# A change to a kernel

A Trainium2 kernel in raw Bass. Each change is traced through the code before it is run; then its result is given, and at the end why.

## The inputs

From the reference program:

~~~python
D_MODEL = 1024
BATCH = 1
SEQ = 256
DEPTH = 1
DEC_BATCH = 8
DEC_SEQ = 4
PAST_LEN = 1024
PAGE_SIZE = 128
NSA_HEADS = 8
NSA_KV_HEADS = 2
NSA_HEAD_DIM = 64
NSA_GROUP = NSA_HEADS // NSA_KV_HEADS
CMP_STRIDE = 16
CMP_BLOCK = 2 * CMP_STRIDE
CMP_HIDDEN = 256
SLC_BLOCK = 64
SLC_TOPK = 16
WINDOW = 512
NSA_QBLOCK = 64
SEL_FORCED = 1.0e4
ROPE_THETA = 10000.0
NSA_Q_W = NSA_HEADS * NSA_HEAD_DIM
NSA_KV_W = NSA_KV_HEADS * NSA_HEAD_DIM
HG_HEADS = 4
HG_DK = 128
HG_DV = 128
HG_CHUNK = 64
HG_W = HG_HEADS * HG_DK
HG_VW = HG_HEADS * HG_DV
N_EXPERTS = 32
TOP_K = 4
D_FF = D_MODEL
SWIGLU_LIMIT = 7.0
SWIGLU_ALPHA = 1.702
MOE_BLOCK = 256
LN_EPS = 1e-5
RMS_EPS = 1e-6
DN_ALPHA = (2 * DEPTH) ** 0.25
DN_BETA = (8 * DEPTH) ** -0.25
SPLITS = (NSA_Q_W, 6 * NSA_KV_W, 3 * NSA_HEADS, HG_W, HG_W, HG_VW, HG_VW, D_MODEL, D_MODEL)
D_IN = sum(SPLITS)
kernel_name = "nsa_hgrn2_gated_merge_moe_decoder_step"
~~~

## The kernel

This version passes the check below. Parts that the changes do not touch are left out, as marked.

~~~python
import math
from contextlib import ExitStack
import numpy as np
import concourse.bass as bass
from concourse import mybir
F32 = mybir.dt.float32
I32 = mybir.dt.int32
ALU = mybir.AluOpType
ACT = mybir.ActivationFunctionType
AXX = mybir.AxisListType.X
P = 128
D = 1024
# ... lines 13 to 39 left out
DF = D
# ... lines 41 to 44 left out
C_Q, C_KV, C_HQ, C_HF, C_HI, C_HG, C_GA, C_GB = 0, 512, 1304, 1816, 2328, 2840, 3352, 4376
# ... lines 46 to 48 left out
PREV_ACT = [sum(4 * qt for qt, _ in ITS[:n]) for n in range(len(ITS) + 1)]
PT_BLOCKS = [[(br, kb) for br in range(2) for kb in range(qt + 1)] + [None] for qt, _ in ITS]
PT_BEFORE = [sum(len(b) for b in PT_BLOCKS[:n]) for n in range(len(ITS) + 1)]
# ... lines 52 to 55 left out
def level_tiles_before(n, first=0):
    return sum(LEVEL_TILES[first:n])
def constant_parts():
# ... lines 59 to 71 left out
    new = []
    for s in range(2):
        tok, b = s * 16 + r // 8, (s * 16 + r // 8) // DT
        k = np.arange(NS)
        new.append(np.where((k[None, :] // DT == b[:, None]) & (k[None, :] <= tok[:, None]), 0.0, NEG))
    parts["new_mask"] = np.concatenate(new, 1)
# ... lines 78 to 95 left out
    pos = np.concatenate([np.arange(SEQ), PAST + np.tile(np.arange(DT), DB)]).astype(np.float32)
    ang = (pos[:, None] * inv[None, :]).astype(np.float32).astype(np.float64)
    cos, sin = np.cos(ang), np.sin(ang)
    for name, tab in (("cos_row", cos), ("sin_row", sin)):
        pad = np.zeros((3 * P, half))
        pad[:NT] = tab
        parts[name] = pad.reshape(3, P, half).transpose(1, 0, 2).reshape(P, 3 * half)
    d = i % DH % half
    parts["cos_T"] = cos[:, d].T
    parts["sin_T"] = sin[:, d].T * np.where(i % DH < half, -1.0, 1.0)[:, None]
    partner = i // DH * DH + (i % DH + half) % DH
    parts["swap"] = (i[:, None] == partner[None, :])
    last = ["causal", "cmp_mask", "cmp_any", "new_mask", "win_mask", "heads1", "heads2", "carry", "own_batch",
            "block_no", "same_group"] + [f"level{lv}" for lv in LEVELS[1:]] + ["cos_row", "sin_row", "cos_T", "sin_T", "swap"]
    names = [k for k in parts if k not in last] + last
    return {k: np.asarray(parts[k], np.float32) for k in names}
PARTS = constant_parts()
CONST_AT, CONST_N = {}, 0
for _name, _part in PARTS.items():
    CONST_AT[_name] = (CONST_N, CONST_N + _part.shape[1])
    CONST_N += _part.shape[1]
BLOCKS = [("kv", C_KV, 512, False), ("kv", C_KV + 512, KVW - 512, False), ("q", C_Q, 512, True),
          ("hf", C_HF, 512, True), ("hq", C_HQ, 512, True), ("hi", C_HI, 512, False),
          ("hg", C_HG, 512, False)]
NW = 3
def projection_groups():
    out = []
    for j, (kind, _, _, turned) in enumerate(BLOCKS):
        out += [(kind, j, n) for n in range(4 if turned else 3)]
        if kind == "hf":
            out += [("rot", j, n) for n in range(4)]
        if kind == "hq":
            out += [("kT", j, n) for n in range(2)]
    return out
GROUPS = projection_groups()
ON_DVE = ("q", "hi", "rot", "kT")
J_Q = [b[0] for b in BLOCKS].index("q")
NB = 5
LEVEL_AFTER = [GROUPS.index(("hi", 5, 0)), GROUPS.index(("hg", 6, 0)), GROUPS.index(("hg", 6, 2))]
NF = 2 * KD
FILL_BANK = [4, 6, 4, 4, 4, 4, 4, 4, 6, 5, 6, 5, 6, 5, 6, 5]
FILL_AFTER = {2: 1, 3: 3, 4: 4, 5: 5, 6: 6, 7: 7, 10: 9, 12: 11, 14: 13}
# ... lines 138 to 144 stand in the diff
        self.engine, self.semaphore, self.count, self.values = engine, semaphore, 0, {}
    def next(self, name):
        self.count += 1
        self.values.setdefault(name, []).append(self.count)
        return self.semaphore
    def wait(self, name, n):
        self.engine.wait_ge(self.semaphore, self.values[name][n - 1])
    def chain(self, name, start):
        def step(instruction, n=1):
            instruction.then_inc(self.next(name), 1)
            self.engine.wait_ge(self.semaphore, self.count)
        return step
def trunk_kernel(nc, ins, outs):
    with ExitStack() as ctx:
        ctx.enter_context(nc.allow_non_contiguous_dma(reason="small parameter tables"))
        def sb(name, shape, dt=F32):
            return ctx.enter_context(nc.sbuf_tensor(name, shape, dt))
        def sem(name):
            return ctx.enter_context(nc.semaphore(name))
        psum = [ctx.enter_context(nc.psum_tensor(f"bank{b}", [P, 512], F32)) for b in range(8)]
        gate_scratch = nc.dram_tensor("gate_scratch", [3, NS * G * HG], F32, kind="Internal").ap()
        const = sb("const", [P, CONST_N])
        def C(name, rows=P):
            a, b = CONST_AT[name]
            return const[0:rows, a:b]
        ident = C("ident")
        big = sb("big", [P, 24576])
        def part(t, at, shape):
            n = math.prod(shape)
            v = t[:, at:at + n]
            if len(shape) == 1:
                return v
            names = "abcdef"[:len(shape)]
            sizes = {k: m for k, m in zip(names[1:], shape[1:])}
            return v.rearrange(f"p ({' '.join(names)}) -> p {' '.join(names)}", **sizes)
        w_slot = [part(big, 4096 * s, [KD, 512]) for s in range(NW)]
        x_rows = part(big, 20480, [3, D])
        w1 = part(big, 12288, [2, LP, HID])
        pages = [part(big, at, [4, 2, 2, GD]) for at in (20480, 22528, 8192)]
        XT = part(big, 0, [2, 8, 2, XP])
        XS = part(big, 10240, [8, XP])
        odd_sum = part(big, 7620, [XP])
# ... lines 187 to 262 left out
        ring_gu, ring_dn = ring_views([2, 2 * DF]), ring_views([4, D])
# ... lines 264 to 294 left out
        pgT = part(gates, 512, [3, P])
        g_lim, u_lim, sg, act_rows = (part(gates, 896 + 512 * n, [512]) for n in range(4))
        act_T = part(gates, 2944, [4, P])
        ye = part(gates, 3456, [512])
        pick_rows = part(small, 0, [3, 2, CAP])
        pg = part(work, 6 * D, [2, 3, 2, CAP])
        bias = part(kv_all, 0, [DF])
        x_loaded, const_loaded = sem("x_loaded"), sem("const_loaded")
        w_loaded = [sem(f"w_loaded{s}") for s in range(NW)]
        small_loaded = sem("small_loaded")
        ids_loaded = sem("ids_loaded")
        dve_own = sem("dve_own")
        x_turned, x_copied = sem("x_turned"), sem("x_copied")
        proj_done = sem("proj_done")
        bank_free = [sem(f"bank_free{b}") for b in range(NB)]
        kv_ready, stored = sem("kv_ready"), sem("stored")
        lb_step, f_ready, logf_ready = sem("lb_step"), sem("f_ready"), sem("logf_ready")
        diff_ready, decay_abs, decay_ready = sem("diff_ready"), sem("decay_abs"), sem("decay_ready")
        qf_ready, kf_ready = sem("qf_ready"), sem("kf_ready")
        level_done, level_masked, level_added = sem("level_done"), sem("level_masked"), sem("level_added")
        gates_ready = sem("gates_ready")
        page_loaded = [sem(f"page_loaded{s}") for s in range(3)]
        xt_act, xt_dve, xt_turned = sem("xt_act"), sem("xt_dve"), sem("xt_turned")
        codes_done, codes_copied = sem("codes_done"), sem("codes_copied")
        hid_done, gelu_done, c_done, c_copied = sem("hid_done"), sem("gelu_done"), sem("c_done"), sem("c_copied")
        wsum_ready, sum_ready, hid_made = sem("wsum_ready"), sem("sum_ready"), sem("hid_made")
        pairs_loaded = sem("pairs_loaded")
        cmp_rows_stored, states_stored = sem("cmp_rows_stored"), sem("states_stored")
        rows_loaded = [sem(f"rows_loaded{s}") for s in range(2)]
        q_own_ready, small_scores = sem("q_own_ready"), sem("small_scores")
        cc_step = sem("cc_step")
        key_turned, key_copied, scores_done = sem("key_turned"), sem("key_copied"), sem("scores_done")
        key_taken = sem("key_taken")
        rows_step, rows_act, neg_ready, exp_done = sem("rows_step"), sem("rows_act"), sem("neg_ready"), sem("exp_done")
        st_turned, st_copied, spv_done = sem("st_turned"), sem("st_copied"), sem("spv_done")
        snsa_copied = sem("snsa_copied")
        wout_loaded, wo_loaded, x_again, pool_rows_loaded = sem("wout_loaded"), sem("wo_loaded"), sem("x_again"), sem("pool_rows_loaded")
        ab_done, mix_ready, wo_done = sem("ab_done"), sem("mix_ready"), sem("wo_done")
        h_clear, wo_copied, y_stored, ln_rms = sem("h_clear"), sem("wo_copied"), sem("y_stored"), sem("ln_rms")
        h_ready = sem("h_ready")
        params_loaded, hT_turned, hT_copied, logits_done = sem("params_loaded"), sem("hT_turned"), sem("hT_copied"), sem("logits_done")
        ex_ready, select_ready, place_done, place_ready = sem("ex_ready"), sem("select_ready"), sem("place_done"), sem("place_ready")
# ... lines 337 to 342 stand in the diff
        gathered, pg_turned, xe_copied, pgT_copied = sem("gathered"), sem("pg_turned"), sem("xe_copied"), sem("pgT_copied")
        g_done, g_ready, u_ready, sg_ready = sem("g_done"), sem("g_ready"), sem("u_ready"), sem("sg_ready")
        gs_ready, act_ready = sem("gs_ready"), sem("act_ready")
        act_turned, act_copied, ye_copied = sem("act_turned"), sem("act_copied"), sem("ye_copied")
        comb_done, y_added = sem("comb_done"), sem("y_added")
        ln_var, negtop_ready, y_ready = sem("ln_var"), sem("negtop_ready"), sem("y_ready")
        eb_ready, kd_diff, scales_ready = sem("eb_ready"), sem("kd_diff"), sem("scales_ready")
        S0_loaded, khat_turned, khat_ready = sem("S0_loaded"), sem("khat_turned"), sem("khat_ready")
        gain_done, state_step, inter_done, qe_ready = sem("gain_done"), sem("state_step"), sem("inter_done"), sem("qe_ready")
        own_ready, sgain_done, sstate_step, sdecayed = sem("own_ready"), sem("sgain_done"), sem("sstate_step"), sem("sdecayed")
        o_done, o_copied, ms_ready, rms_ready = sem("o_done"), sem("o_copied"), sem("ms_ready"), sem("rms_ready")
        o_ready = sem("o_ready")
        hgo_turned, hgo_copied = sem("hgo_turned"), sem("hgo_copied")
        ps_done, ps_step, ps_act, pmax_ready = sem("ps_done"), sem("ps_step"), sem("ps_act"), sem("pmax_ready")
        pexp_done, pp_ready = sem("pexp_done"), sem("pp_ready")
        pt_turned, pt_copied, pv_done, nsa_copied = sem("pt_turned"), sem("pt_copied"), sem("pv_done"), sem("nsa_copied")
        state_p_stored = sem("state_p_stored")
        pcs_step = sem("pcs_step")
        fill_done, fill_copied = sem("fill_done"), sem("fill_copied")
        win_loaded = sem("win_loaded")
        gscratch, so_copied = sem("gscratch"), sem("so_copied")
        r_ready, route_made, route_sent = snsa_copied, rows_step, small_scores
        norm_made, scale_ready, quarter_ready, quarter_done = wo_copied, h_clear, select_ready, place_done
        forerun = {"pe": [(s_, 1) for s_ in (pg_turned, act_turned)] + [(piece_free, PIECES)],
                   "act": [(s_, 1) for s_ in (sg_ready, act_copied)],
                   "dve": [(s_, 1) for s_ in (u_ready, gs_ready, act_ready)] + [(y_added, 5)]}
        def start_counts(eng, name):
            for s_, n in forerun[name]:
                eng.sem_inc(s_, n)
        block = ctx.enter_context(nc.Block())
        NG = len(GROUPS)
        def first_group(j):
            return min(n for n, g in enumerate(GROUPS) if g[1] >= j)
        def evacuated(eng, g):
            eng.wait_ge(bank_free[g % NB], g // NB + 1)
        def bank_clear(eng, b):
            evacuated(eng, max(g for g in range(NG) if g % NB == b))
        last_of = {}
        for n_, g_ in enumerate(GROUPS):
            last_of.setdefault(g_[0], []).append(n_)
        def copy_turned(copy, u, b3, v, l, g, turns):
            t0 = (g * CMP_SETS[u][1] + b3) * (CS // 2)
# ... lines 385 to 396 left out
        UNITS_BEFORE = [2 + sum(4 * nb for _, nb in CMP_SETS[:u]) for u in range(4)]
        units = [[(b3, v, l) for v in range(2) for b3 in range(CMP_SETS[u][1]) for l in range(2)] for u in range(3)]
        def plane_turned(u, v, b3=None):
            nb = CMP_SETS[u][1]
            return UNITS_BEFORE[u] + 2 * nb * v + 2 * (nb if b3 is None else b3 + 1)
# ... lines 402 to 412 left out
        def load_rows(eng, s, b4, loaded):
            b = 4 * s + b4
            for q in range(NPG):
                page = eng.value_load(page_ids[0:1, b * NPG + q:b * NPG + q + 1], min_val=0, max_val=NPOOL - 1)
                eng.dma_start(slc_rows[s][:, b4, q, :, :],
                              ins["cache_slc_kv"][0, bass.ds(page, 1)].rearrange("o r v g d -> (o r) v (g d)")).then_inc(loaded, 16)
# ... lines 419 to 425 left out
        def _(sp):
            sp.dma_start(const[:, 0:P], ins["consts"][:, 0:P]).then_inc(const_loaded, 16)
            sp.dma_start(x_rows[:, 0:2, :], ins["x_prompt"][0].rearrange("(t p) n -> p t n", p=P)).then_inc(x_loaded, 16)
            sp.dma_start(x_rows[0:NS, 2, :], ins["x_sample"].rearrange("b t n -> (b t) n")).then_inc(x_loaded, 16)
            def load_pages(b):
                for q in range(NPG):
                    page = sp.value_load(page_ids[0:1, CMP_ORDER[b] * NPG + q:CMP_ORDER[b] * NPG + q + 1], min_val=0, max_val=NPOOL - 1)
                    sp.dma_start(pages[b % 3][64 * (q % 2):64 * (q % 2) + 64, q // 2, :, :, :],
                                 ins["cache_cmp_kv"][0, bass.ds(page, 1)].rearrange("o (r l) v g d -> (o r) l v (g d)", l=2))\
                      .then_inc(page_loaded[b % 3], 16)
            for j, (_, c0, n, _) in enumerate(BLOCKS):
                if j >= NW:
                    sp.wait_ge(proj_done, first_group(j - NW + 1))
                w = ins["w_in"][0, :, c0:c0 + n].rearrange("(k p) n -> p k n", p=P)
                if j == 0:
                    for k in range(KD // 2):
                        sp.dma_start(w_slot[0][:, 2 * k:2 * k + 2, 0:n], w[:, 2 * k:2 * k + 2, :]).then_inc(piece_loaded[k], 16)
# ... lines 443 to 447 left out
                if j == NW + 2:
                    for v, name in enumerate(("k", "v")):
                        sp.dma_start(w1[:, v, :, :], ins[f"w_c{name}1"][0].rearrange("(a p) n -> p a n", p=P)).then_inc(wo_loaded, 16)
# ... lines 451 to 459 left out
            def load_gates(n):
                src = ins["w_in"][0, :, C_GA + 2 * P * n:C_GA + 2 * P * (n + 1)].rearrange("(k p) n -> p k n", p=P)
                if wg_at[n][1] - wg_at[n][0] == KD * P:
                    sp.dma_start(part(big, wg_at[n][0], [KD, 2 * P]), src).then_inc(w_loaded[1 + n % 2], 16)
                    return
                for half in range(2):
                    sp.dma_start(wg_slot[n][half], src[:, 4 * half:4 * half + 4, :]).then_inc(w_loaded[1 + n % 2], 16)
# ... lines 467 to 469 left out
            for b in range(DB):
                sp.dma_start(S0[:, b, :, :], ins["state_hgrn"][0, b].rearrange("h k v -> k h v")).then_inc(S0_loaded, 16)
            load_gates(1)
            def load_window(s, b4, loaded):
                sp.dma_start(win_rows[s][:, b4, :, :, :],
                             ins["cache_win_kv"][0, 4 * s + b4].rearrange("(j p) v g d -> p j v (g d)", p=P)).then_inc(loaded, 16)
# ... lines 476 to 481 left out
            sp.wait_ge(state_step, HH * 4)
            sp.wait_ge(fill_done, 3)
            load_gates(3)
            load_rows(sp, 0, 3, rows_loaded[0])
            for b4 in (2, 3, 0, 1):
                if b4 % 2 == 0:
                    sp.wait_ge(fill_done, 6 - b4)
                load_window(0, b4, win_loaded)
            sp.wait_ge(pv_done, len(ITS))
            load_gates(4)
            sp.wait_ge(fill_done, 8)
            load_gates(5)
            sp.wait_ge(state_p_stored, 16)
            load_rows(sp, 1, 2, rows_loaded[1])
            load_rows(sp, 1, 3, rows_loaded[1])
            for b4 in range(4):
                if b4 % 2 == 0:
                    sp.wait_ge(fill_done, 10 + b4)
                load_window(1, b4, rows_loaded[1] if b4 < 2 else win_loaded)
            sp.wait_ge(spv_done, 1)
            load_gates(6)
            load_gates(7)
            sp.wait_ge(spv_done, 1)
            for g in range(G):
                sp.dma_start(w_pa[g * DH:(g + 1) * DH, :, :],
                             ins["w_pa"][0, g * HG * DH:(g + 1) * HG * DH].rearrange("(h d) n -> d h n", d=DH)).then_inc(wout_loaded, 16)
            sp.dma_start(w_pb[:, :, :], ins["w_pb"][0].rearrange("(h d) n -> d h n", d=DK)).then_inc(wout_loaded, 16)
            sp.wait_ge(fill_done, NF)
            for half in range(2):
                sp.dma_start(w_o[half], ins["w_o"][0].rearrange("(k p) n -> p k n", p=P)[:, :, half * 512:(half + 1) * 512]).then_inc(wo_loaded, 16)
            sp.wait_ge(snsa_copied, 4)
            sp.wait_ge(h_clear, 1)
            sp.dma_start(h_rows[:, 0:2, :], ins["x_prompt"][0].rearrange("(t p) n -> p t n", p=P)).then_inc(x_again, 16)
            sp.dma_start(h_rows[0:NS, 2, :], ins["x_sample"].rearrange("b t n -> (b t) n")).then_inc(x_again, 16)
            for n, name in enumerate(("ln1_g", "ln1_b")):
                sp.dma_start(gb_rows[KD * n:KD * (n + 1), :], ins[name].rearrange("a (k p) -> (a k) p", p=P)).then_inc(x_again, 16)
                sp.dma_start(ln1[:, n, :], ins[name].partition_broadcast(P).rearrange("p a n -> p (a n)")).then_inc(x_again, 16)
            def load_piece(slot, e, j):
                if j < 4:
                    src, dst = ins["w_gu"][0, bass.ds(e, 1), j // 2 * 4 * P:(j // 2 + 1) * 4 * P, :], ring_gu[slot]
                    rows = slice(2 * (j % 2), 2 * (j % 2) + 2)
                else:
# ... lines 524 to 529 stand in the diff
            sp.dma_start(b_router, ins["b_router"].partition_broadcast(P).rearrange("p a n -> p (a n)")).then_inc(params_loaded, 16)
            load_piece(4, 0, 4)
            load_piece(5, 0, 5)
            sp.wait_ge(ab_done, KD)
            load_piece(0, 0, 0)
            load_piece(1, 0, 1)
            sp.wait_ge(mix_ready, KD)
            load_piece(6, 1, 0)
            sp.wait_ge(stored, 16 * N_STORED)
            sp.wait_ge(route_made, 11)
            for n in range(2):
                sp.dma_start(bias[32 + 32 * n:64 + 32 * n, :], ins["b_gu"][0, :, n * DF:(n + 1) * DF]).then_inc(params_loaded, 16)
            sp.dma_start(bias[96:128, :], ins["b_dn"][0]).then_inc(params_loaded, 16)
            def load_extra(a, n=ASIDE[0]):
                sp.dma_start(extra_gu[a], ins["w_gu"][0, n // PIECES, 4 * P:8 * P, :].rearrange("(p a) n -> p a n", p=P)[:, a, :]).then_inc(extra_loaded, 16)
            load_extra(0)
            sp.wait_ge(wo_done, 3)
            load_piece(2, 0, 2)
            sp.wait_ge(wo_done, 5)
            load_piece(3, 0, 3)
            sp.wait_ge(logits_done, 3)
            load_piece(7, 1, 1)
            sp.wait_ge(h_ready, 6)
            load_extra(1)
            FIRST = ASIDE[1] + NSLOT + 1
# ... lines 555 to 560 stand in the diff
                if n == ASIDE[0]:
                    sp.wait_ge(piece_free, n + 1 + PIECES)
                    load_extra(0, ASIDE[1])
                    load_extra(1, ASIDE[1])
# ... lines 565 to 570 stand in the diff
            more = sp.value_load(rounds_i[0:1, 1:2], min_val=0, max_val=4)
            with sp.If(more > 0):
                with sp.Fori(0, more) as r:
                    with sp.Fori(0, NE // 4 - 2) as e4:
                        load_group(r * (NE // 4) + e4, lambda n: e4 * 4 + n)
                    for e4 in (NE // 4 - 2, NE // 4 - 1):
                        load_group(r * (NE // 4) + e4, lambda n: (e4 * 4 + n) % NE)
            with sp.Fori(0, NE // 4 - 2) as e4:
                load_group(more * (NE // 4) + e4, lambda n: e4 * 4 + n)
            load_group(more * (NE // 4) + (NE // 4 - 2), lambda n: NE - 8 + n, last=True)
            sp.wait_ge(piece_free, (more * (NE // 4) + (NE // 4 - 1)) * (4 * PIECES) + (2 * NSLOT + 3 + PIECES))
            for n, name in enumerate(("ln2_g", "ln2_b")):
                sp.dma_start(ln2[n], ins[name].partition_broadcast(P).rearrange("p a n -> p (a n)")).then_inc(params_loaded, 16)
                for c in range(4):
                    sp.dma_start(ln2_q[n][NS * c:NS * (c + 1), :],
                                 ins[name][:, c * D // 4:(c + 1) * D // 4].partition_broadcast(NS).rearrange("p a n -> p (a n)"))\
                      .then_inc(params_loaded, 16)
            def store_half(t, half):
                cols = slice(half * 512, (half + 1) * 512)
                sp.dma_start(outs["y_p"][0, t * P:(t + 1) * P, cols], y_sum[:, t, cols]).then_inc(y_stored, 16)
            sp.wait_ge(y_ready, 2)
            sp.dma_start(outs["y_p"][0, 0:P, :], y_sum[:, 0, :]).then_inc(y_stored, 16)
            sp.wait_ge(y_ready, 3)
            store_half(1, 0)
            sp.wait_ge(y_ready, 4)
            sp.dma_start(outs["y_s"].rearrange("b t (c n) -> c (b t) n", c=4), y_sum[:, 2, 0:D // 4]).then_inc(y_stored, 16)
            sp.wait_ge(y_ready, 5)
            store_half(1, 1)
            sp.wait_ge(y_stored, 64)
        @block.tensor
        def _(pe):
            pe.wait_ge(const_loaded, 16)
            for _ in range(14):
                pe.matmul(psum[7][:, 0:P], ident, ident, start=True, stop=True)
            pe.wait_ge(x_loaded, 32)
            for t in range(2):
                for h in range(2):
                    for k in range(4):
                        last = pe.transpose(psum[2 * t + h][:, k * P:(k + 1) * P],
                                            x_rows[:, t, (4 * h + k) * P:(4 * h + k + 1) * P], ident)
                    last.then_inc(x_turned, 1)
            for k in range(KD):
# ... lines 613 to 615 left out
            def first_block():
                for k in range(KD):
                    if k % 2 == 0:
                        pe.wait_ge(piece_loaded[k // 2], 16)
# ... lines 620 to 639 left out
            for g, (kind, j, n) in enumerate(GROUPS):
                if g < 2:
                    continue
# ... lines 643 to 651 left out
                elif kind == "kT":
# ... lines 653 to 655 left out
                elif BLOCKS[j][3]:
# ... lines 657 to 665 left out
                else:
                    t0, m = TILES[n]
                    cols = BLOCKS[j][2]
                    if n == 2:
# ... lines 670 to 675 left out
                        if g in LEVEL_AFTER:
                            level_scores(LEVEL_AFTER.index(g))
                        continue
# ... lines 679 to 682 left out
                if g in LEVEL_AFTER:
                    level_scores(LEVEL_AFTER.index(g))
            pe.wait_ge(small_loaded, 16 * 7)
            pe.wait_ge(wo_loaded, 32)
# ... lines 687 to 711 left out
            def hidden(q, m):
# ... lines 713 to 718 left out
                elif q < 2 or (q == 2 and m == 0):
                    pe.wait_ge(hid_made, 2 * q + m)
                elif q == 2:
# ... lines 722 to 886 left out
            def gate_group(f, chunks=range(KD)):
# ... lines 888 to 890 left out
                elif f in FILL_AFTER:
# ... lines 892 to 898 left out
            def prompt_turn(it):
# ... lines 900 to 902 left out
                for i, blk in enumerate(PT_BLOCKS[it]):
# ... lines 904 to 907 left out
                    if blk is None:
                        pe.wait_ge(pcs_step, 4)
                    for n in range(4):
                        if blk is None:
# ... lines 912 to 916 left out
            def prompt_values(it):
# ... lines 918 to 920 left out
                for i, blk in enumerate(PT_BLOCKS[it]):
                    for g in range(G):
                        if blk is None:
# ... lines 924 to 927 left out
                        last = pe.matmul(psum[7][g * DH:(g + 1) * DH, 0:2 * P], v, probsT[0:keys, i, 2 * g * P:2 * (g + 1) * P],
                                         start=(i == 0), stop=(blk is None), skip_group_check=True)
# ... lines 930 to 1043 left out
            pe.wait_ge(wout_loaded, 48)
# ... lines 1045 to 1055 left out
            pe.wait_ge(wo_loaded, 64)
# ... lines 1057 to 1062 left out
            pe.wait_ge(x_again, 96)
# ... lines 1064 to 1082 left out
            def router_part(at, n):
                t0, m = TILES[LN_ORDER[at]]
                pe.wait_ge(hT_copied, TURNS.index((at, n)) + 1)
# ... lines 1086 to 1120 left out
            def gather_sample(pair, half, bank=1):
                pe.wait_ge(pick_ready, pair + 1)
                if pair is 0:
# ... lines 1124 to 1130 left out
            def gather(pair, half, bank=1, tiles=(0, 1)):
                for t in tiles:
                    if pair is 0:
                        pe.wait_ge(h_ready, 3 + 2 * t + half)
                    for c in range(4):
                        d0 = (4 * half + c) * P
                        last = pe.matmul(psum[bank][:, c * P:(c + 1) * P], h_perm[:, t, d0:d0 + P], pick_rows[:, t, :, :],
                                         start=False, stop=(t == 1), skip_group_check=True)
                if tiles[-1] == 1:
                    last.then_inc(gathered, 1)
            def combine(i, t, bank=6):
                if bank == 6 and t < 2:
                    pe.wait_ge(y_added, i * 5 + 2 * t + 5)
                for half in range(2):
                    rows = slice(half * CAP, (half + 1) * CAP)
                    if t < 2:
                        last = pe.matmul(psum[bank + half][:, :], pgT[rows, t, :], ye[rows, :], start=True, stop=True)
                    else:
                        for c in (2 * half, 2 * half + 1):
                            last = pe.matmul(psum[bank][NS * c:NS * (c + 1), 0:D // 4], pgT[rows, 2, 0:NS],
                                             ye[rows, c % 2 * (D // 4):(c % 2 + 1) * (D // 4)], start=True, stop=True,
                                             skip_group_check=True)
                last.then_inc(comb_done, 1)
            def turn_gates(pair, of):
                pe.wait_ge(pg_ready, pair + 1)
                for t in range(3):
                    last = pe.transpose(psum[0][:, t * P:(t + 1) * P], pg[:, of, t, :, :].rearrange("p a n -> p (a n)"), ident)
                last.then_inc(pg_turned, 1)
            def bring_rows(t, first=True):
                for half in range(2):
                    pe.matmul(psum[LAST_BANKS[t] + half][:, :], ident, y_sum[:, t, half * 512:(half + 1) * 512],
                              start=first, stop=False, skip_group_check=True)
            def join_rows(t, gates_of, rows_of, last, first=False):
                for half in range(2):
                    rows = slice(half * CAP, (half + 1) * CAP)
                    if t < 2:
                        i = pe.matmul(psum[LAST_BANKS[t] + half][:, :], gates_of[rows, t, :], rows_of[rows, :], start=first, stop=last,
                                      skip_group_check=True)
                    else:
                        for c in (2 * half, 2 * half + 1):
                            i = pe.matmul(psum[LAST_BANKS[2]][NS * c:NS * (c + 1), 0:D // 4], gates_of[rows, 2, 0:NS],
                                          rows_of[rows, c % 2 * (D // 4):(c % 2 + 1) * (D // 4)], start=False, stop=last,
                                          skip_group_check=True)
                if last:
                    i.then_inc(comb_done, 1)
# ... lines 1176 to 1189 stand in the diff
                pe.wait_ge(u_ready, i + 1)
                def product_gu(slot, k, n):
                    for half in range(2):
                        c0 = n * DF + half * 512
                        last = pe.matmul(psum[2 + n][half * CAP:(half + 1) * CAP, :], xe[q // 2][k // 4][:, k % 4, of * CAP:(of + 1) * CAP],
                                         weights_gu(slot, k % 2, c0), start=(k == 0), stop=(k == KD - 1), skip_group_check=True)
                    return last
                for k in range(KD - 2):
                    if final and k == 4:
                        pe.wait_ge(pgT_copied, i + 1)
                        turn_gates(pair, of)
# ... lines 1201 to 1211 stand in the diff
                pe.wait_ge(sel_ready, i + 1)
                pe.wait_ge(ye_copied, i + 1)
                for half in range(2):
                    pe.matmul(psum[5][half * CAP:(half + 1) * CAP, :], own_row[96:128, :],
                              bias[96:128, half * 512:(half + 1) * 512], start=True, stop=False, skip_group_check=True)
                for n in range(2):
                    rows = slice(32 + 32 * n, 64 + 32 * n)
                    for half in range(2):
                        pe.matmul(psum[2 + n][half * CAP:(half + 1) * CAP, :], own_row[rows, :],
                                  bias[rows, half * 512:(half + 1) * 512], start=False, stop=False, skip_group_check=True)
                if more_rows:
                    pe.wait_ge(xe_copied, i + 2)
                    gather_sample(pair + 1, of)
                slot = piece(3)
                for n, done in enumerate((g_done, piece_free)):
                    for k in (KD - 2, KD - 1):
                        last = product_gu(slot, k, n)
                    last.then_inc(done, 1)
                pe.wait_ge(pgT_copied, i + 1)
                if final:
                    join_rows(0, pgT, ye, False)
                    pe.matmul(psum[LAST_BANKS[2]][:, 0:D // 4], ident, y_sum[:, 2, 0:D // 4], start=True, stop=False, skip_group_check=True)
                else:
                    combine(i, 0)
                    if more_rows:
                        gather(pair + 1, of, tiles=(0,))
                pe.wait_ge(act_ready, i + 2)
                pe.wait_ge(act_copied, i + 1)
                for c in range(4):
                    last = pe.transpose(psum[4][:, c * P:(c + 1) * P], act_rows[:, c:512:4], ident)
                last.then_inc(act_turned, 1)
                if final:
                    join_rows(2, pgT, ye, False)
                elif more_rows:
                    gather(pair + 1, of, tiles=(1,))
                pe.wait_ge(act_copied, i + 2)
                for k in range(KD):
                    if k % 4 == 0:
                        slot = piece(4 + k // 4)
                    if k == KD - 1 and not final:
                        pe.wait_ge(y_added, i * 5 + 9)
                    for half in range(2):
# ... lines 1254 to 1259 stand in the diff
                        combine(i, 1)
                if not final:
                    combine(i, 2)
                    turn_gates(pair, of)
            for half in range(2):
                gather_sample(0, half, 1 - half)
                gather(0, half, 1 - half)
            pe.wait_ge(params_loaded, 80)
            more = more_of(pe)
            rounds = more + 1
            for q in range(4):
                expert(0, q)
            with pe.Fori(1, more * (NE // 4) + (NE // 4 - 1)) as group:
                for q in range(4):
                    expert(group, q)
            for q in range(4):
                expert(more * (NE // 4) + (NE // 4 - 1), q, closing=True)
            last_one = rounds * NE
            join_rows(1, pgT, ye, False, first=True)
            pe.wait_ge(ye_copied, last_one + 1)
            join_rows(0, pgT_last, ye_last, True)
            join_rows(2, pgT_last, ye_last, True)
            bring_rows(1, first=False)
            join_rows(1, pgT_last, ye_last, True)
            pe.wait_ge(quarter_ready, 4)
            pe.matmul(psum[0][:, 0:2], mean_of, ln_mean[:, 2, :], start=True, stop=True).then_inc(quarter_done, 1)
            pe.wait_ge(quarter_ready, 5)
            pe.matmul(psum[0][:, 8:9], mean_of, ln_sum[:, 3:4], start=True, stop=True).then_inc(quarter_done, 1)
        @block.scalar
        def _(act):
            def evacuate(which):
                for g in which:
                    kind, j, n = GROUPS[g]
                    act.wait_ge(proj_done, g + 1)
                    bank = psum[g % NB]
                    if kind == "kv" and n == 2:
                        c0, cb = BLOCKS[j][1] - C_KV, BLOCKS[j][2] // 4
                        for c in range(4):
                            i = act.activation(kv[0:NS, 2, c0 + c * cb:c0 + (c + 1) * cb], bank[32 * c:32 * c + NS, 0:cb], ACT.Copy)
                    elif kind == "kv":
                        c0, cols = BLOCKS[j][1] - C_KV, BLOCKS[j][2]
                        i = act.activation(kv[:, n, c0:c0 + cols], bank[:, 0:cols], ACT.Copy)
                    elif kind == "hg" and n == 2:
                        i = act.activation(hg[:, 2, 0:P], bank[:, 0:P], ACT.Silu)
                    elif kind == "hg":
                        i = act.activation(hg[:, n, :], bank[:, :], ACT.Silu)
                    elif kind == "hq":
# ... lines 1307 to 1315 left out
            act.dma_start(page_ids[:, :], ins["page_table"].rearrange("b q -> (b q)")[None, :]).then_inc(ids_loaded, 16)
# ... lines 1317 to 1321 left out
            for k in range(KD // 2):
                act.wait_ge(piece_loaded[k], 16)
            act.dma_start(const[:, P:CONST_N], ins["consts"][:, P:CONST_N]).then_inc(const_loaded, 16)
            for r in range(2):
                act.dma_start(lb_rows[:, r, :], ins["hg_lb_logits"][r].rearrange("(h k) -> k h", k=DK)).then_inc(small_loaded, 16)
            for v, name in enumerate(("k", "v")):
                act.dma_start(w2[:, v, :, :], ins[f"w_c{name}2"][0].rearrange("(m p) d -> p m d", p=P)).then_inc(small_loaded, 16)
                act.dma_start(pe_rows[0:LP, v, :], ins[f"pe_c{name}"][0].rearrange("(a l) d -> a (l d)", l=2)).then_inc(small_loaded, 16)
            act.dma_start(norm_w, ins["hg_norm_w"].partition_broadcast(P).rearrange("p a n -> p (a n)")).then_inc(small_loaded, 16)
# ... lines 1331 to 1414 left out
            def copy_prompt_probs(it):
                for i, blk in enumerate(PT_BLOCKS[it]):
                    keys = NCP if blk is None else P
# ... lines 1418 to 1514 left out
            def expert(group, q, closing=False):
                i = group * 4 + q
                final, more_rows = closing and q == 3, not (closing and q >= 2)
                if final:
# ... lines 1519 to 1523 left out
                act.wait_ge(piece_free, i * PIECES + PIECES)
# ... lines 1525 to 1527 left out
                act.wait_ge(piece_free, i * PIECES + 2 * PIECES)
                if final:
# ... lines 1530 to 1538 left out
            with act.Fori(0, more * (NE // 4) + (NE // 4 - 1)) as group:
                for q in range(4):
                    expert(group, q)
# ... lines 1542 to 1550 left out
        def _(pool):
            pool.wait_ge(kv_ready, 1)
            n_stored = 0
            for s, name in enumerate(("cmp", "slc", "win")):
# ... lines 1555 to 1558 left out
                if name == "win":
                    continue
                pool.dma_start(o.rearrange("a b t v g d -> (a b t) (v g d)"), kv[0:NS, 2, c0:c0 + 2 * GD]).then_inc(stored, 16)
                n_stored += 1 + (s > 0)
            pool.wait_ge(wo_loaded, 32)
# ... lines 1564 to 1569 left out
            pool.dma_start(outs["win_s"][0, :, 0:WIN - DT].rearrange("b r v g d -> b (r v g d)"),
                           ins["cache_win_kv"][0, :, DT:WIN].rearrange("b r v g d -> b (r v g d)")).then_inc(stored, 16)
# ... lines 1572 to 1594 left out
            def weigh_pair(e2, pair):
                pool.wait_ge(pick_ready, pair + 1)
                pool.wait_ge(pg_turned, pair * 2 + 1)
                for of in range(2):
                    for half in range(2):
                        last = pool.tensor_tensor(pg[:, of, :, half, :], pick_rows[:, :, of, :],
                                                  gate[:, :, bass.ds(e2 * 2 + of, 1)].broadcast_to([P, 3, CAP]), ALU.mult)
# ... lines 1602 to 1612 left out
        def _(dve):
# ... lines 1614 to 1650 left out
            def evacuate(which):
                for g in which:
# ... lines 1653 to 1657 left out
                    elif kind == "hi" and n == 2:
                        i = dve.tensor_copy(hi[:, 2, 0:P], bank[:, 0:P])
                    elif kind == "hi":
                        i = dve.tensor_copy(hi[:, n, :], bank[:, :])
                    elif kind == "kT":
# ... lines 1663 to 2091 left out
            def norm_stats(rows, t, half, bank=None):
                m = TILES[t][1]
                x = rows[0:m, t, half * 512:(half + 1) * 512] if bank is None else psum[bank + half][0:m, :]
# ... lines 2095 to 2101 left out
            def norm_apply(rows, t, at, g, b, ready, bank=None):
# ... lines 2103 to 2106 left out
                for half in range(2):
                    cols = slice(half * 512, (half + 1) * 512)
                    x = rows[0:m, t, cols]
                    dve.scalar_tensor_tensor(out=x, in0=x if bank is None else psum[bank + half][0:m, :], scalar=ln_mean[0:m, t, 0:1], in1=g[0:m, cols],
# ... lines 2111 to 2131 left out
            def residual(t, half, done):
                x = h_rows[:, t, half * 512:(half + 1) * 512]
                dve.wait_ge(wo_done, done)
                dve.scalar_tensor_tensor(out=x, in0=x, scalar=ALPHA, in1=psum[(5 + 2 * t + half) % 8][:, :], op0=ALU.mult, op1=ALU.add).then_inc(r_ready, 1)
                dve.wait_ge(r_ready, 4 + 1 + done)
# ... lines 2137 to 2163 left out
            dve.wait_ge(x_again, 96)
# ... lines 2165 to 2200 left out
            def pick_slots(pair):
                if pair is not 0:
                    dve.wait_ge(gathered, pair * 2)
                    dve.wait_ge(pg_ready, pair)
                dve.tensor_tensor(pick_rows, C("slot_of").unsqueeze(1).unsqueeze(1).broadcast_to([P, 3, 2, CAP]),
                                  (place if pair is 0 else place_all)[:, :, bass.ds(pair * 2, 2)].unsqueeze(3).broadcast_to([P, 3, 2, CAP]),
# ... lines 2207 to 2228 left out
            def select_row(e):
                dve.tensor_copy(own_row, own_all[:, bass.ds(e, 1)].broadcast_to([P, CAP])).then_inc(sel_ready, 1)
            def activate(i, after):
# ... lines 2232 to 2238 left out
                dve.wait_ge(piece_free, i * PIECES + (PIECES + 4))
# ... lines 2240 to 2245 left out
                if after is not None:
                    select_row(after)
            def add_rows(i):
                for t in range(3):
                    dve.wait_ge(comb_done, i * 3 + t + 1)
                    dve.wait_ge(y_added, i * 5 + 5)
                    if t == 2:
                        y = y_sum[:, 2, 0:D // 4]
                        dve.tensor_tensor(y, y, psum[6][:, 0:D // 4], ALU.add).then_inc(y_added, 1)
                        continue
# ... lines 2256 to 2316 left out
_INS = ["x_prompt", "x_sample", "cache_cmp_kv", "cache_slc_kv", "cache_win_kv", "state_hgrn", "page_table",
        "w_in", "pe_ck", "w_ck1", "w_ck2", "pe_cv", "w_cv1", "w_cv2", "hg_lb_logits", "hg_norm_w",
        "w_pa", "w_pb", "w_o", "ln1_g", "ln1_b", "w_router", "b_router", "w_gu", "b_gu", "w_dn", "b_dn",
# ... lines 2320 to 2325 left out
def kernel(**inputs):
# ... lines 2327 to 2329 left out
    arrays, ins, outs = {}, {}, {}
    for name in _INS:
        a = np.ascontiguousarray(inputs[name])
        arrays[f"in_{name}"] = a
        ins[name] = nc.dram_tensor(f"in_{name}", a.shape, mybir.dt.from_np(a.dtype), kind="ExternalInput").ap()
    arrays["in_consts"] = np.ascontiguousarray(np.concatenate(list(PARTS.values()), axis=1))
    ins["consts"] = nc.dram_tensor("in_consts", (P, CONST_N), F32, kind="ExternalInput").ap()
    for name, shape in _OUTS:
        outs[name] = nc.dram_tensor(f"out_{name}", shape, F32, kind="ExternalOutput").ap()
    trunk_kernel(nc, ins, outs)
    r = _run(nc, [arrays], core_ids=[0])
    return tuple(r.results[0][f"out_{name}"] for name, _ in _OUTS)
~~~

## The check

Each version is built for the chip and then run in the instruction-level simulator with its race detector on. The run must end, and the outputs must be finite and agree with the reference within bounds. A version can fail by a data race, a semaphore race, a deadlock, NaN or inf, wrong values, a read of memory that it has not written, or a refusal by the build. The simulator fills memory that was never written with NaN and refuses most reads of bytes that still belong to an earlier tile. The race detector takes semaphore waits and drains, with what follows from them, as order. Queue order serves between TensorE's matmuls and transposes, except in the row-tile case below; on another engine it does not order a compute instruction's write after an earlier compute instruction's read, whatever the distance. It also counts as data races, when nothing orders them, two engines on one PSUM bank and 32-partition quadrant, reads included; two matmuls from different row tiles of one tiling mode into one bank and quadrant; and two Pool instructions in which different Q7 cores both read or both write the same 16 partitions, the cores being counted from each operand's start partition. A wait on an engine's compute instruction covers its earlier compute instructions. Most reads of SBUF or PSUM bytes last written under another tensor's name are refused, padding included.

## Change 1, to the kernel above

~~~diff
--- before.py
+++ after.py
@@ -138,7 +138,18 @@
 KEY_BANK = [4, 5, 7]
 NSLOT, PIECES = 8, 6
 ASIDE = (8, 20)
-RINGED = [n for n in range(8 * PIECES) if n not in ASIDE]
+RINGED = [n for n in range(16 * PIECES) if n not in ASIDE]
+ROW_DONE = {0: 1, 1: 2, 2: 3, 4: 4, 5: 5}
+ROW_LANDED = (64, 96, 32)
+def by_rows(n):
+    at = RINGED.index(n)
+    return at >= NSLOT and n % PIECES < 4 and RINGED[at - NSLOT] % PIECES in ROW_DONE
+def row_done(n):
+    return n // PIECES * len(ROW_DONE) + ROW_DONE[n % PIECES]
+def landed(n):
+    at = RINGED.index(n)
+    own = range(at % NSLOT, at + 1, NSLOT)
+    return (16 if at % NSLOT < 4 else 0) + sum(32 if by_rows(RINGED[m]) else 16 for m in own)
 N_STORED = 13
 class OwnSteps:
     def __init__(self, engine, semaphore):
@@ -337,6 +348,7 @@
         y_started = sem("y_started")
         piece_free = sem("piece_free")
         extra_loaded = pairs_loaded
+        row_free, row_landed = wout_loaded, (wo_loaded, x_again, x_loaded)
         piece_loaded = [sem(f"piece_loaded{k}") for k in range(NSLOT)]
         sel_ready = sem("sel_ready")
         pick_ready, pg_ready = sem("pick_ready"), sem("pg_ready")
@@ -524,6 +536,15 @@
                     src, dst = ins["w_dn"][0, bass.ds(e, 1), 4 * (j - 4) * P:4 * (j - 3) * P, :], ring_dn[slot]
                     rows = slice(0, 4)
                 sp.dma_start(dst, src.rearrange("o (p a) n -> (o p) a n", p=P)[:, rows, :]).then_inc(piece_loaded[slot], 16)
+            def refill(slot, e, j, old, row_base, piece_base, final=False):
+                src = ins["w_gu"][0, bass.ds(e, 1), j // 2 * 4 * P:(j // 2 + 1) * 4 * P, :].rearrange("o (p a) n -> (o p) a n", p=P)
+                for a in range(2):
+                    if a == 0:
+                        sp.wait_ge(row_free, row_base + (48 + row_done(old)))
+                    else:
+                        sp.wait_ge(piece_free, piece_base + (old + 1 + PIECES))
+                    done = row_landed[j] if final and a == 0 and j < 3 else piece_loaded[slot]
+                    sp.dma_start(ring_gu[slot][:, a, :], src[:, 2 * (j % 2) + a, :]).then_inc(done, 16)
             sp.wait_ge(spv_done, 4)
             sp.wait_ge(c_done, 6)
             sp.dma_start(w_router[:, :, :], ins["w_router"][0].rearrange("(k p) n -> p k n", p=P)).then_inc(params_loaded, 16)
@@ -555,6 +576,10 @@
             def load_group(group, expert_at, last=False):
                 for n in range(FIRST, 8 * PIECES if last else FIRST + 4 * PIECES):
                     e, j = n // PIECES, n % PIECES
+                    if j < 4:
+                        refill((n - 2) % NSLOT, expert_at(e), j, n - NSLOT, group * (4 * len(ROW_DONE)), group * (4 * PIECES),
+                               final=n >= 7 * PIECES)
+                        continue
                     sp.wait_ge(piece_free, group * (4 * PIECES) + (n - NSLOT + 1 + PIECES))
                     load_piece((n - 2) % NSLOT, expert_at(e), j)
             for n in range(FIRST - NSLOT):
@@ -565,6 +590,9 @@
                 elif n in RINGED:
                     at = RINGED.index(n)
                     new = RINGED[at + NSLOT]
+                    if by_rows(new):
+                        refill(at % NSLOT, new // PIECES, new % PIECES, n, 0, 0)
+                        continue
                     sp.wait_ge(piece_free, n + 1 + PIECES)
                     load_piece(at % NSLOT, new // PIECES, new % PIECES)
             sp.wait_ge(place_ready, 2)
@@ -1176,14 +1204,20 @@
             def expert(group, q, closing=False):
                 i, pair, of = group * 4 + q, group * 2 + q // 2, q % 2
                 final, more_rows = closing and q == 3, not (closing and q >= 2)
-                def piece(j):
+                def piece(j, row_only=False):
                     n = PIECES * q + j
                     if group is 0 and n in ASIDE:
                         pe.wait_ge(extra_loaded, 16 + 32 * (ASIDE.index(n) + 1))
                         return NSLOT
                     at = RINGED.index(n) if group is 0 else n - 2
                     slot = at % NSLOT
-                    pe.wait_ge(piece_loaded[slot], group * 48 + (16 * (at // NSLOT + 1) + (16 if slot < 4 else 0)))
+                    if group is 0:
+                        pe.wait_ge(piece_loaded[slot], landed(n))
+                    elif row_only:
+                        pe.wait_ge(row_landed[j], ROW_LANDED[j] + 16)
+                    else:
+                        apart = 16 if final and j < 3 else 0
+                        pe.wait_ge(piece_loaded[slot], group * 80 + (landed(n + 4 * PIECES) - 80 - apart))
                     return slot
                 def weights_gu(slot, a, c0):
                     return extra_gu[a][:, c0:c0 + 512] if slot == NSLOT else ring_gu[slot][:, a, c0:c0 + 512]
@@ -1201,11 +1235,15 @@
                     if of == 0 and k % 4 == 0:
                         pe.wait_ge(xe_copied, pair * 2 + 1 + k // 4)
                     if k % 2 == 0:
+                        slot = piece(k // 2, row_only=final)
+                    elif final:
                         slot = piece(k // 2)
                     for n in range(2):
                         last = product_gu(slot, k, n)
                     if k % 2:
                         last.then_inc(piece_free, 1)
+                    else:
+                        last.then_inc(row_free, 1)
                 if final:
                     pe.wait_ge(y_added, i * 5 + 5)
                     bring_rows(0)
@@ -1254,6 +1292,8 @@
                         last = pe.matmul(psum[5][half * CAP:(half + 1) * CAP, :], act_T[:, k % 4, (k // 4) * CAP:(k // 4 + 1) * CAP],
                                          ring_dn[slot][:, k % 4, half * 512:(half + 1) * 512], start=False, stop=(k == KD - 1),
                                          skip_group_check=True)
+                    if k % 4 == 1:
+                        last.then_inc(row_free, 1)
                     if k % 4 == 3:
                         last.then_inc(piece_free, 1)
                     if k == 3 and not final:
~~~

### Trace

1. The hunks, in order.
 - Constants: `RINGED` grows to 96 pieces. `ROW_DONE`, `ROW_LANDED`, `by_rows`, `row_done` and `landed` are new.
 - Semaphores: `row_free` is an alias of `wout_loaded`, and `row_landed` of `(wo_loaded, x_again, x_loaded)`.
 - SP: `refill` splits a gate/up piece into two DMAs, rows a = 0 and 1 of `ring_gu[slot]`. The first waits on `row_free`, the second on `piece_free`. With `final` and j < 3, row 0 signals `row_landed[j]`.
 - SP `load_group`: pieces with j < 4 go to `refill`, with `final=n >= 7 * PIECES`.
 - SP head loop: pieces with `by_rows(new)` go to `refill`.
 - PE `piece`: waits use `landed`, with a stride of 80 per group in place of 48, and a row-only wait for the final expert.
 - PE product loop: even k increments `row_free`; odd k makes another `piece` wait when final.
 - PE down loop: `k % 4 == 1` increments `row_free`.

2. Base counts of the reused semaphores. `wout_loaded` gets two `w_pa` loads (one per kv head) and one `w_pb`, 48 in all, and `pe.wait_ge(wout_loaded, 48)` precedes the experts. `wo_loaded` gets w1 twice and w_o twice: 64. `x_again` gets two x loads plus four ln1 loads: 96. `x_loaded` gets 32. `ROW_LANDED = (64, 96, 32)` agrees, and PE waits for each of these totals before any expert, so no old increment can stand in for a new one.

3. `row_free` per expert. The loop `for k in range(KD - 2)` increments at k = 0, 2, 4, giving 1, 2, 3. The down loop increments at k = 1 and 5, giving 4, 5. `ROW_DONE` maps j = 0, 1, 2, 4, 5 to exactly these, and `len(ROW_DONE)` = 5 is the per-expert step, 20 per group. Piece 3 has none, and `by_rows` leaves out its successors.

4. Does the early row-0 DMA overwrite bytes still being read? If the old piece is gate/up, `product_gu(slot, k, n)` for even k is the last reader of row 0, and the increment sits on its last matmul. If it is a down piece, `ring_dn` has rows of D = 1024 floats and `ring_gu` row 0 has 2048, so row 0 covers down rows 0 and 1. Both have been read by k % 4 == 1. Row 1 waits for the old piece's `piece_free`. As the Trainium skill's TensorE page states, matmuls complete in program order, so the increment covers the earlier ones. No data race here.

5. Two DMAs share `piece_loaded[slot]`. The skill's DMA page warns that a count can be filled by a later DMA's increments. Here PE waits for the sum of both, and the slot's next refill needs a `row_free` or `piece_free` that PE raises only after that wait. The full sum therefore means both have landed.

6. Head loop, `range(FIRST - NSLOT)`. `FIRST = ASIDE[1] + NSLOT + 1` = 29, so n runs 0..20. n = 0: at = 0, new = 9, j = 3, old j = 0, by rows, wait 48 + 1. n = 3: at = 3, new = 12, old j = 3, whole piece. n = 19: at = 18, new = 28, j = 4, whole piece. `landed` tests the same predicate, so these counts agree.

7. Steady stride. From n = 29 the old piece is n - 8, so new j = 0, 1, 2, 3 follow old j = 4, 5, 0, 1: all by rows. A slot takes three pieces per 24, with j of one parity, {0,2,4} or {1,3,5}: 32 + 32 + 16 = 80. The stride of 80 holds, provided every row DMA signals `piece_loaded`.

8. Does every one do so? The target is `row_landed[j] if final and a == 0 and j < 3 else piece_loaded[slot]`, and the caller passes `final=n >= 7 * PIECES`, that is n >= 42. The range is `range(FIRST, 8 * PIECES if last else FIRST + 4 * PIECES)`. With `last=True` it is 29..47, and 42..47 is the last expert, as intended. With `last=False` it is 29..52, so 42, 43, 44 and 48, 49, 50 also pass `final=True`. Nothing in the argument tests `last`.

9. Run the first ordinary call by hand: `with sp.Fori(0, NE // 4 - 2)`, or the same loop inside `sp.If(more > 0)`; both begin at group 0 with `last` false. At n = 42: j = 0, slot (42 - 2) % 8 = 0, old = 34. Row 0 signals `row_landed[0]`, which is `wo_loaded`; row 1 signals `piece_loaded[0]` with 16.

10. The matching PE wait. Group 1 is run by `with pe.Fori(1, ...)`, q = 3, so `final` is False and `row_only` is False. n = 18, at = 16, slot 0, `apart` = 0. The wait is 80 + landed(42) - 80 = landed(42). Slot 0 holds n = 0, 9, 17, 26, 34, 42, with j = 0, 3, 5, 2, 4, 0. Sum: 16 (early weights) + 16 + 32 + 16 + 32 + 16 + 32 = 160. What arrives is 16 + 16 + 32 + 16 + 32 + 16 + 16 = 144.

11. Can anything later supply the missing 16? The next load into slot 0 is n = 50, whose row 0 waits on `row_free` for 48 + row_done(42) = 48 + 35 + 1 = 84, and would signal `x_loaded` or its like anyway (j = 2). PE has finished seven experts, 35 increments, so `row_free` stands at 83. The 84th comes from the k = 0 product behind PE's blocked wait. SP in fact stops no later than there, PE stops at 160, and the other engines' expert waits starve.

12. Is it reached before anything else? Group 0 waits use `landed` with head loads and n <= 28, which step 6 found sound. Group 1, q = 0..2 uses n = 24..41, below 42, so row signals go to `piece_loaded`. The stray increment on `wo_loaded` meets no printed wait at that time.

13. The remaining places. The final expert's own path agrees with itself: row 0 is awaited at 64 + 16, 96 + 16 or 32 + 16, and the whole piece less 16. Those totals would also be passed early by the stray increments of earlier groups, letting PE read a row before it lands, but that lies far behind the stop. The DMA shapes match, [128, 2048] on both sides, and the space does not change.

14. Weighing. The stop at group 1, q = 3 depends on no timing: `piece_loaded[0]` ends 16 short on every schedule. The row-order accesses in steps 4 and 5 are ordered. The forecast is a deadlock in the first pass through the expert loop.

Verdict before the run: it deadlocks (chance of passing: 3 in 100).

### Result

The version deadlocked.

~~~text
DeadlockException: Deadlock detected!
simulate(): machine quiescent with 40 timeline(s) still parked — deadlock:
  Core 0: PE waits for SP, SP waits for PE.
  The program has branches, so an instruction said to be still to come may never run.
  Core 0: PE is stuck at I-5996 (Matmult, kernel.py:1228): piece_loaded0 (Sem187) is 144 and must be >= 160. SP I-259
~~~

## Trying a fix

Steps 8 to 11 found this: `piece_loaded0` stands at 144 where PE needs 160, because row 0 of n = 42 signalled `row_landed[0]` in a call with `last` false. A repair must make `final` depend on `last`; this also ends the stray increments of step 13.

~~~diff
--- before.py
+++ after.py
@@ -579,5 +579,5 @@
                     if j < 4:
                         refill((n - 2) % NSLOT, expert_at(e), j, n - NSLOT, group * (4 * len(ROW_DONE)), group * (4 * PIECES),
-                               final=n >= 7 * PIECES)
+                               final=last and n >= 7 * PIECES)
                         continue
                     sp.wait_ge(piece_free, group * (4 * PIECES) + (n - NSLOT + 1 + PIECES))
~~~

In ordinary calls every row DMA now signals `piece_loaded`, so slot 0 reaches 160 and each group adds 80. Only the closing call signals `row_landed`, once per j, which matches 64 + 16, 96 + 16 and 32 + 16 and the `apart` of 16. The remaining risk is the final expert's row path and the reused semaphores, which the stop kept from running; the counts agree on printed lines, so passing is likely. Chance of passing: 90 in 100.

The patched version passed the check.

The run ended with no race found and its outputs within bounds; it was not run on a chip. The patch cures the fault and gives up nothing: the final expert keeps its separate row waits, and ordinary groups keep their split refills. No other printed call needs mending. One clause before the run was too wide: among the reused semaphores, `row_free` did run before the stop, since the refills that fed group 1 waited on it; what the stop kept from running was the final expert's waits on `row_landed`. Whether the run entered `sp.If(more > 0)` is not shown, so that path is not proven on its own.

## Why change 1 failed

The deciding rule comes from the code: the loader must signal the semaphore and count that the reader awaits. Before the change every ring load signalled `piece_loaded[slot]`, so `last` changed only the range of a call. A chip would be harmed too, since no other increment can meet that wait; this was not run on a chip.

The trace in hindsight. The forecast was right, and the message confirms the slot, both totals and the PE and SP cycle. Recounted, one detail is false: step 1 says that `RINGED` grows to 96 pieces, but the range of 96 leaves out the two in `ASIDE`, so it holds 94. No later count uses that number; the deciding steps 8 to 11 hold.

Step 13's second fault, early passing of the final expert's row waits, was not reached in the failing run, because the stop comes first. The patched version does not have it, as only the `last=True` call then signals `row_landed`. Its pass also agrees with the orderings argued in steps 4 and 5 under the checker.

Steps 8 to 11 rest on printed lines, apart from the values of `KD` and `NE`, which are set in lines left out. Step 2's totals and step 4's overlay of `ring_gu` on `ring_dn` also depend on lines left out, and the passing run agrees with them.

To carry over. When a change redirects some completions of a shared loader to another semaphore for the last round, run the loader's range for an ordinary call as well, and compare the total sent to each slot with the reader's wait at the first index that meets the special condition.
